# A change to a kernel

A Trainium2 kernel in raw Bass. Each change is traced through the code before it is run; then its result is given, and at the end why.

## The inputs

From the reference program:

~~~python
D_MODEL = 2048
BATCH = 1
SEQ = 256
DEPTH = 2
DEC_BATCH = 8
DEC_SEQ = 8
PAST_LEN = 2048
PAGE_SIZE = 128
N_EVEN = (DEPTH + 1) // 2
N_ODD = DEPTH // 2
NORM_EPS = 1e-5
NEG_INF = -1e30
SSD_INNER = D_MODEL
SSD_HEADDIM = 64
SSD_HEADS = SSD_INNER // SSD_HEADDIM
SSD_GROUPS = 4
SSD_STATE = 128
SSD_CONV = 4
SSD_CHUNK = 128
CONV_CH = SSD_INNER + 2 * SSD_GROUPS * SSD_STATE
SC_DIM = D_MODEL
SC_WIDTH = 3
EV_SPLITS = [SSD_INNER, CONV_CH, SSD_HEADS, SC_DIM, SC_DIM, SC_DIM, SC_DIM]
EV_IN = sum(EV_SPLITS)
EV_MIX = SSD_INNER + SC_DIM
ATT_HEADS = 16
KV_HEADS = 4
HEAD_DIM = 128
Q_PER_KV = ATT_HEADS // KV_HEADS
ATT_Q = ATT_HEADS * HEAD_DIM
ATT_KV = KV_HEADS * HEAD_DIM
ATT_IN = 2 * ATT_Q + 2 * ATT_KV
MOBA_BLOCK = 256
MOBA_TOPK = 3
MOBA_QCHUNK = 16
PAGES_PER_BLOCK = MOBA_BLOCK // PAGE_SIZE
N_MEM = 256
CA_HEADS = 4
CA_HEAD_DIM = 128
CA_W = CA_HEADS * CA_HEAD_DIM
kernel_name = 'hybrid_ssd_shortconv_moba_memxattn_step'
~~~

The reference program's inputs, by name, type and shape:

~~~text
x_prompt: float32 [1, 256, 2048]
x_sample: float32 [8, 8, 2048]
mem_prompt: float32 [1, 256, 2048]
cache_k: float32 [1, 160, 128, 4, 128]
cache_v: float32 [1, 160, 128, 4, 128]
page_table: int32 [8, 16]
state_conv: float32 [1, 8, 3, 3072]
state_ssm: float32 [1, 8, 32, 64, 128]
state_sc: float32 [1, 8, 2, 2048]
cache_mem_k: float32 [2, 8, 256, 4, 128]
cache_mem_v: float32 [2, 8, 256, 4, 128]
norm_mix_w: float32 [2, 2048]
norm_cross_w: float32 [2, 2048]
norm_mem_w: float32 [2, 2048]
final_norm_w: float32 [2048]
ev_w_in: float32 [1, 2048, 13344]
ev_conv_w: float32 [1, 4, 3072]
ev_conv_b: float32 [1, 3072]
ev_dt_bias: float32 [1, 32]
ev_a_log: float32 [1, 32]
ev_d_skip: float32 [1, 32]
ev_norm_w: float32 [1, 2048]
ev_sc_w: float32 [1, 3, 2048]
ev_w_out: float32 [1, 4096, 2048]
od_w_in: float32 [1, 2048, 5120]
od_w_out: float32 [1, 2048, 2048]
ca_w_q: float32 [2, 2048, 1024]
ca_w_kv: float32 [2, 2048, 1024]
ca_w_out: float32 [2, 512, 2048]
~~~

## The kernel

This version passes the check below. Parts that the changes do not touch are left out, as marked.

~~~python
from contextlib import ExitStack, contextmanager
import numpy as np
import concourse.bass as bass
from concourse import mybir
F32 = mybir.dt.float32
F32R = mybir.dt.float32r
I32 = mybir.dt.int32
ACT = mybir.ActivationFunctionType
ALU = mybir.AluOpType
AX = mybir.AxisListType
ds = bass.ds
D = 2048
KC = D // 128
# ... lines 14 to 34 left out
VA_MIX, VA_CROSS, VA_FIN, VA_EV, VA_MEM, VA_N = 0, 32, 64, 80, 96, 128
# ... lines 36 to 44 left out
    same = (np.arange(64)[:, None] // TS) == (np.arange(64)[None, :] // TS)
# ... lines 46 to 71 left out
class Trunk:
    def __init__(self, nc, d):
        self.nc, self.d = nc, d
        self.src, self.through = [], []
        self.tile_bank, self.prior = [], []
        self.held = []
    def sems(self, label, names):
        made = {n: self.nc.alloc_semaphore(name=f"{label}_{n}") for n in names}
        self.held.append(made)
        return made
    def retire(self, keep):
        gone = [m for m in self.held if all(m is not k for k in keep)]
        self.held = list(keep)
        self.nc.clear_and_free_semaphores([x for m in gone for x in m.values()])
    def at(self, name, kb, shape, dtype=F32):
# ... lines 87 to 101 left out
class Proj:
    def __init__(self, e, srcs, cols=128, ntok=T, banks=(0, 1, 2, 3)):
        self.e, self.ntok, self.slots = e, ntok, len(srcs)
        self.tps = cols // 128
        self.kch = KC // self.tps
        self.slot0, self.tile0 = len(e.src), len(e.tile_bank)
        self.tiles = self.slots * self.tps
        for i, s in enumerate(srcs):
            e.src.append((s, cols))
            e.through.append(self.tile0 + (i + 1) * self.tps)
        for t in range(self.tiles):
            b = banks[t % len(banks)]
            e.prior.append(max([i for i, x in enumerate(e.tile_bank) if x == b], default=None))
            e.tile_bank.append(b)
    def bank(self, t):
        return self.e.bank[self.e.tile_bank[self.tile0 + t]]
    def parts(self, pe, t, rhs, ready=None):
# ... lines 119 to 125 left out
        if e.prior[g] is not None:
# ... lines 127 to 147 left out
    def begin(self, pe, tiles, ks, rhs):
        e, n = self.e, self.slot0 + tiles[0] // self.tps
        pe.wait_ge(e.w_hi, n + 1)
        for t in tiles:
            if e.prior[self.tile0 + t] is not None:
# ... lines 153 to 162 left out
    def end(self, pe, tiles, ks, rhs):
        e = self.e
        for t in tiles:
            (hi, lo), out = self.halves(t), self.bank(t)[:, 0:self.ntok]
            for k in ks:
                for w, x in ((hi, rhs(k)[0]), (hi, rhs(k)[1]), (lo, rhs(k)[0])):
                    m = e.nc.tensor.matmul(out, w[:, k, :], x, start=False, stop=k == ks[-1] and w is lo, skip_group_check=True)
# ... lines 170 to 172 left out
class MemProj:
    def __init__(self, e, w):
        self.e = e
        self.slot0 = self.tile0 = len(e.tile_bank)
        wv = w.rearrange("(c p) n -> p c n", p=128)
        for i in range(8):
            half, g = divmod(i, 4)
            e.src.append((wv[:, 4 * g:4 * g + 4, 512 * half:512 * half + 512], 512))
            e.through.append(self.tile0 + i + 1)
            e.prior.append(None)
            e.tile_bank.append(2 * half + g % 2)
# ... lines 184 to 207 left out
class Chain:
    def __init__(self, sem):
        self.sem, self.n = sem, 0
# ... lines 211 to 214 left out
    def hold(self, eng, n=None):
        eng.wait_ge(self.sem, self.n if n is None else n)
class Fills:
    def __init__(self, e, s, banks):
        self.e, self.s, self.banks = e, s, banks
        self.items, self.nth, self.count = [], [], {"v": 0, "s": 0}
# ... lines 221 to 245 left out
class Opening:
# ... lines 247 to 250 left out
    def __init__(self, e, kv):
# ... lines 252 to 302 left out
    def pool(self, pool):
        e, s, d, f = self.e, self.s, self.e.d, self.f
        vec = [("norm_mix_w", 0, VA_MIX), ("norm_cross_w", 0, VA_CROSS),
               ("final_norm_w", 0, VA_FIN), ("ev_norm_w", 0, VA_EV),
               ("ev_conv_w", 1, VB_CW), ("ev_conv_b", 1, VB_CB), ("ev_sc_w", 2, 0)]
        for name, t, row in vec:
            a = d[name]
            if len(a.shape) > 1:
                a = a.rearrange("a b -> (a b)" if len(a.shape) == 2 else "a b c -> (a b c)")
            n = a.shape[0] // 128
            pool.dma_start(self.rows[row:row + n, t, :], a.rearrange("(r p) -> r p", p=128)).then_inc(s["rows_in"], 16)
        e.nc.gpsimd.memset(self.xr[TSA:128, 2, :], 0.0).then_inc(s["x_pad"], 1)
        w = d["ev_w_in"][0].rearrange("(c p) n -> p c n", p=128)[:, :, OFF_DT:OFF_DT + SSD_HEADS]
        pool.wait_ge(s["x_in"], 32)
        for i in range(2):
            pool.dma_start(self.wdt[i][:], w[:, KC // 2 * i:KC // 2 * i + KC // 2, :]).then_inc(s["dtw_in"], 16)
        def store(layer, half):
            pool.wait_ge(e.bank_free, self.kv[layer].tile0 + 4 * half + 4)
            pool.dma_start(d[("mem_k_o", "mem_v_o")[half]][layer, 0].rearrange("(t p) h n -> p t (h n)", p=128), self.kvrows[:, half]).then_inc(s["stored"], 16)
        store(0, 0)
        store(0, 1)
        pool.wait_ge(s["mem_lo"], 2 * KC)
        pool.dma_start(self.crows[0:24, :], d["state_conv"][0].rearrange("b j n -> (b j) n")).then_inc(s["conv_in"], 16)
        pool.wait_ge(s["x_lo"], KC)
        pool.dma_start(e.spill, e.xt[:].rearrange("p c t -> p (c t)")).then_inc(s["spilled"], 16)
        store(1, 0)
        pool.wait_ge(e.pe_tile, self.kv[1].tile0 + 8)
        pool.dma_start(self.srows[0:16, :], d["state_sc"][0].rearrange("b j n -> (b j) n")).then_inc(s["sc_in"], 16)
        store(1, 1)
# ... lines 332 to 346 left out
    def tensor(self, pe):
# ... lines 348 to 353 left out
        for i in range(16):
            layer, j = divmod(i, 8)
            if layer == 0 and j < 4:
                pe.wait_ge(s["mem_lo"], 4 * j + 4)
            if layer == 1 and j < 4:
                pe.wait_ge(s["mem_lo"], KC + 4 * j + 4)
            if layer and j % 4 == 0:
                pe.wait_ge(e.bank_free, self.kv[0].tile0 + j + 4)
            self.kv[layer].slot(pe, j, self.mem_split)
# ... lines 363 to 400 left out
    def mem_high(self, act, layer, c):
        e = self.e
        src = self.memt[:, c, :] if layer else e.bank[self.f.banks[self.mem[c // 2] % 3]][:, 256 * (c % 2):256 * (c % 2) + 256]
        e.nc.scalar.activation(self.mem_split[0][:, c, :], src, ACT.Copy,
                               scale=e.va[:, VA_MEM + KC * layer + c:VA_MEM + KC * layer + c + 1]).then_inc(self.s["mem_hi"], 1)
# ... lines 406 to 467 left out
    def mem_low(self, dve, layer, c):
        e, s, i = self.e, self.s, c // 2
        if layer == 0 and i == 0:
            dve.wait_ge(s["mem_hi_v"], c + 1)
        else:
            dve.wait_ge(s["mem_hi"], KC * layer + c - 1)
        if layer == 0 and c % 2 == 0:
            self.f.out_of(dve, self.mem[i])
        e.nc.vector.scalar_tensor_tensor(self.mem_split[1][:, c, :], self.memt[:, c, :], e.va[:, VA_MEM + KC * layer + c:VA_MEM + KC * layer + c + 1],
# ... lines 477 to 482 left out
    def rows_out(self, dve, layer, half):
        e, s = self.e, self.s
        self.kv[layer].done(dve, 4 * half + 3)
        if layer:
# ... lines 487 to 557 left out
class Conv:
    PAD = CW - 1 + TP + NB * (CW - 1 + TS)
    SEMS = ["zeroed", "hist", "step", "conv_done", "silu_done", "tails"]
    def __init__(self, e, p, opening):
        self.e, self.p, self.o = e, p, opening
        self.s = e.sems("conv", self.SEMS)
        self.pad = [e.at(f"conv_pad{i}", 182 + 1.375 * i, [128, self.PAD]) for i in range(2)]
        self.y = [e.at(f"conv_y{i}", 184.75 + 1.375 * i, [128, self.PAD]) for i in range(2)]
        self.chain = Chain(self.s["step"])
# ... lines 567 to 616 left out
class ShortConv:
    PAD = SCW - 1 + TP + NB * (SCW - 1 + TS)
    SEMS = ["zeroed", "hist", "step", "conv_done", "tails", "gate", "made"]
    def __init__(self, e, p, opening):
        self.e, self.p, self.o = e, p, opening
        self.s = e.sems("sc", self.SEMS)
        self.t1 = e.at("sc_c", 182, [128, T])
        self.pad = e.at("sc_pad", 183.25, [128, self.PAD])
        self.y = e.at("sc_y", 184.625, [128, self.PAD])
        self.u = e.at("sc_u", 186, [128, T])
        self.t2 = e.at("sc_gate", 187.25, [128, T])
        self.chain = Chain(self.s["step"])
# ... lines 629 to 706 left out
class Scan:
# ... lines 708 to 714 left out
    def __init__(self, e, opening, conv):
        nc = e.nc
        self.e, self.o, self.conv = e, opening, conv
        self.s = e.sems("scan", self.SEMS)
        ring = e.sems("scan", [f"s0_{k}{i}" for k in ("in", "stored") for i in range(4)])
        self.s0_in, self.s0_stored = [[ring[f"s0_{k}{i}"] for i in range(4)] for k in ("in", "stored")]
        self.chain = Chain(self.s["step"])
        H3 = [128, 3, SSD_HEADS]
        self.a, self.acs, self.dtd = e.at("scan_a", 200.375, H3)[:], e.at("scan_acs", 200.75, H3), e.at("scan_dtd", 201.125, H3)
        self.etot = e.at("scan_etot", 201.5, H3)
        self.etot_hp = e.at("scan_etot_hp", 201.875, [128, KC, NB])
        self.sp3 = e.at("scan_sums3", 202.375, [96, T], F32R)
        self.dhp = e.at("scan_dhp", 203.625, [128, KC])
        self.head = e.at("head_rows", 203.6875, [128, 2, SSD_HEADS])
        self.x, self.u, self.q, self.w = [e.at(f"softplus_{n}", 188 + 0.375 * i, H3) for i, n in enumerate("xuqw")]
        self.dec = e.at("scan_dec", 189.5, H3)
        self.th, self.th2 = e.at("sums_hi", 191, [96, T], F32R), e.at("sums_lo_r", 192.25, [96, T], F32R)
        self.tl = e.at("sums_lo", 193.5, [96, T])
        self.tot8 = e.at("batch_totals", 194.75, [SSD_HEADS, NB])
        self.sel = e.at("sel3", 194.875, [96, SSD_HEADS])
        self.spm, self.onesr = e.at("sums_by_head", 195.5, [96, 8, 128], F32R), e.at("ones_r", 199.5, [96, 128], F32R)
        self.drow = e.at("d_skip_row", 195.125, [128, SSD_HEADS])
        self.mx, self.ce = e.at("scan_mx", 4, [128, 8, 128]), e.at("scan_ce", 8, [128, 8, 128])
        self.s0 = [e.at(f"s0_{i}", 12 + 2 * i, [128, 4, 128]) for i in range(4)]
        self.s0t = [e.at(f"s0t_{i}", 20 + 2 * i, [128, 512]) for i in range(2)]
        self.xr, self.xd = e.at("scan_xr", 174, [128, 512]), e.at("scan_xd", 176, [128, 512])
        self.st, self.pst = e.at("scan_state", 178, [128, 512]), e.at("state_rows", 180, [128, 4, 128])
        self.bmk = e.at("b_masked", 188.5, [TSA, 4, 128])
        self.btok, self.cbm = e.at("scan_btok", 192.5, [128, 128]), e.at("scan_cbm", 193, [128, 128])
# ... lines 744 to 772 left out
    def pool(self, pool):
        s, d = self.s, self.e.d
        pool.wait_ge(self.o.s["spilled"], 16)
        def load(q):
            pool.dma_start(self.s0[q % 4][:], group_rows(d["state_ssm"], self.ORDER[q % NB])[q // NB]).then_inc(self.s0_in[q % 4], 16)
        for q in range(4):
            load(q)
        for g in range(GROUPS):
            pool.wait_ge(s["pst_out"], g + 1)
            pool.dma_start(group_rows(d["ssm_prompt_o"], 0)[g], self.pst[:]).then_inc(s["pst_stored"], 16)
            for i in range(NB):
                q = NB * g + i
                pool.wait_ge(s["new_out"], q + 1)
                pool.dma_start(group_rows(d["ssm_sample_o"], self.ORDER[i])[g], self.s0[q % 4][:]).then_inc(self.s0_stored[q % 4], 16)
                if q + 4 < NB * GROUPS:
                    pool.wait_ge(self.s0_stored[q % 4], 16 * (q // 4 + 1))
                    load(q + 4)
# ... lines 790 to 1110 left out
class Gate:
    SEMS = ["silu", "gated", "first", "squared", "added", "sums", "var", "std", "rstd", "normed", "y_hi", "y_lo", "ysc_hi", "ysc_lo",
            "xt_in", "step"]
    def __init__(self, e, p, scan, sc):
        self.e, self.p, self.scan, self.sc = e, p, scan, sc
        self.s = e.sems("gate", self.SEMS)
        self.rg = e.at("group_r", 144, [128, GROUPS, T])
        self.z = [e.at(f"gate_z{i}", 149 + 1.25 * i, [128, T]) for i in range(2)]
        self.sq = e.at("gate_sq", 151.5, [128, T])
        self.acc = e.at("gate_sums", 152.75, [128, T])
        self.ysc_split = [e.at("ysc_hi", 184, [128, KC, T], F32R), e.at("ysc_lo", 154, [128, KC, T], F32R)]
        self.y_split = [e.at("y_hi", 84, [128, KC, T], F32R), e.at("y_lo", 124, [128, KC, T], F32R)]
    def pool(self, pool):
        e = self.e
        pool.wait_ge(self.scan.s["joined"], 3 * GROUPS)
        pool.wait_ge(self.scan.s["incoming"], NB * GROUPS)
        pool.dma_start(e.xt[:].rearrange("p c t -> p (c t)"), e.spill).then_inc(self.s["xt_in"], 16)
    def scalar(self, act, t):
# ... lines 1129 to 1134 left out
        if t:
# ... lines 1136 to 1143 left out
            else:
                if c % 4 > 1:
                    act.wait_ge(s["added"], c - c // 4 - 1)
                a(self.sq[:], e.xbc(c), ACT.Square).then_inc(s["squared"], 1)
# ... lines 1148 to 1158 left out
    def vector_square(self, dve, c):
# ... lines 1160 to 1164 left out
        dve.wait_ge(s["squared"], n)
        if c % 4 > 1:
            dve.wait_ge(s["added"], n - 1)
        v.tensor_tensor(self.acc[:], self.acc[:], self.sq[:], ALU.add).then_inc(s["added"], 1)
    def vector_ysc(self, dve, c):
        e, s = self.e, self.s
        dve.wait_ge(s["ysc_hi"], c + 1)
        e.nc.vector.tensor_tensor(self.ysc_split[1][:, c, :], e.ysc[:, c, :], self.ysc_split[0][:, c, :].bitcast(F32),
                                  ALU.subtract).then_inc(s["ysc_lo"], 1)
    def sums(self, pe, g):
        e, s = self.e, self.s
        pe.wait_ge(s["added"], 3 * g + 3)
        pe.wait_ge(s["first"], g + 1)
        if g >= 2:
            pe.wait_ge(s["var"], g - 1)
        else:
            pe.wait_ge(self.scan.s["new_out"], NB * GROUPS)
        e.nc.tensor.matmul(e.bank[6 + g % 2][:, 0:T], e.ones, self.acc[:], start=True, stop=True).then_inc(s["sums"], 1)
    def variance(self, dve, g):
        e, s = self.e, self.s
        dve.wait_ge(s["sums"], g + 1)
        e.nc.vector.tensor_scalar(self.rg[:, g, :], e.bank[6 + g % 2][:, 0:T], 1.0 / 512, EPS, ALU.mult, ALU.add).then_inc(s["var"], 1)
    def root(self, act, g):
        s = self.s
        act.wait_ge(s["var"], g + 1)
        self.e.nc.scalar.activation(self.rg[:, g, :], self.rg[:, g, :], ACT.Sqrt).then_inc(s["std"], 1)
    def inverse(self, dve, g):
        s = self.s
        dve.wait_ge(s["std"], g + 1)
        self.e.nc.vector.reciprocal(self.rg[:, g, :], self.rg[:, g, :]).then_inc(s["rstd"], 1)
    def norm(self, dve, c):
        e, s = self.e, self.s
        dve.wait_ge(s["rstd"], c // 4 + 1)
        e.nc.vector.scalar_tensor_tensor(e.xbc(c), e.xbc(c), e.va[:, VA_EV + c:VA_EV + c + 1], self.rg[:, c // 4, :],
                                         ALU.mult, ALU.mult).then_inc(s["normed"], 1)
    def y_high(self, act, c):
        e, s = self.e, self.s
        act.wait_ge(s["normed"], c + 1)
        e.nc.scalar.activation(self.y_split[0][:, c, :], e.xbc(c), ACT.Copy).then_inc(s["y_hi"], 1)
    def y_low(self, dve, c):
        e, s = self.e, self.s
        dve.wait_ge(s["y_hi"], c + 1)
        e.nc.vector.tensor_tensor(self.y_split[1][:, c, :], e.xbc(c), self.y_split[0][:, c, :].bitcast(F32), ALU.subtract).then_inc(s["y_lo"], 1)
    def ysc_rhs(self, k):
        return self.ysc_split[0][:, k, :], self.ysc_split[1][:, k, :]
    def y_rhs(self, k):
        return self.y_split[0][:, k, :], self.y_split[1][:, k, :]
class TailRows:
    SEMS = ["turned", "out_v", "out_s", "stored"]
    def __init__(self, e, scan, conv, sc):
        self.e, self.scan, self.conv, self.sc = e, scan, conv, sc
        self.s = e.sems("tails", self.SEMS)
        self.rows = [e.at(f"tail_rows{i}", 174 + 2 * i, [27, 512]) for i in range(4)]
        self.f = Fills(e, self.s, (3, 4, 5))
        self.count = CCH // 4 + KC // 4
        for i in range(self.count):
            src, c, n = (e.tail, 4 * i, 27) if i < 6 else (e.sctail, 4 * (i - 6), 18)
            self.f.add("s", [(128 * a, src[:, c + a, :], 128, n) for a in range(4)], n, 512, self.rows[i % 4][0:n, :])
    def tensor(self, pe, i):
        if i == 0:
            pe.wait_ge(self.scan.s["pst_out"], GROUPS)
            pe.wait_ge(self.scan.s["s0t"], NB * GROUPS)
            pe.wait_ge(self.conv.s["tails"], CCH)
            pe.wait_ge(self.sc.s["tails"], KC)
        if i < self.count:
            self.f.tensor(pe, i)
    def scalar(self, act, i):
        if i == 0:
            act.wait_ge(self.scan.s["pst_stored"], 16 * GROUPS)
        if i < self.count:
            if i >= 4:
                act.wait_ge(self.s["stored"], 32 * (i - 3))
            self.f.copy(act, i)
    def pool(self, pool):
        d, s = self.e.d, self.s
        for i in range(self.count):
            self.f.out_of(pool, i)
            k = "conv" if i < 6 else "sc"
            cs = slice(512 * i, 512 * i + 512) if i < 6 else slice(512 * (i - 6), 512 * (i - 6) + 512)
            n, per = (3, 24) if i < 6 else (2, 16)
            pool.dma_start(d[f"{k}_prompt_o"][0, 0][:, cs], self.rows[i % 4][0:n, :]).then_inc(s["stored"], 16)
            pool.dma_start(d[f"{k}_sample_o"][0].rearrange("b j n -> (b j) n")[:, cs], self.rows[i % 4][n:n + per, :]).then_inc(s["stored"], 16)
# ... lines 1247 to 1253 stand in the diff
        self.s = e.sems(label, self.SEMS)
        self.sq = [e.at(f"{label}_sq{i}", sq_kb + 1.25 * i, [128, T]) for i in range(2)]
        if wcol is not None:
            self.split = [e.at(f"{label}_x_hi", 104, [128, KC, T], F32R), e.at(f"{label}_x_lo", 184, [128, KC, T], F32R)]
    def vector(self, dve, t):
        e, p = self.e, self.p
        p.done(dve, t)
        e.nc.vector.tensor_tensor(e.xt[:, t, :], e.xt[:, t, :], p.bank(t)[:, 0:T], ALU.add).then_inc(e.bank_free, 1)
    def scalar(self, act, t):
        e, s, a = self.e, self.s, self.e.nc.scalar.activation
        act.wait_ge(e.bank_free, self.p.tile0 + t + 1)
        if self.wcol is not None:
            a(self.split[0][:, t, :], e.xt[:, t, :], ACT.Copy, scale=e.va[:, self.wcol + t:self.wcol + t + 1]).then_inc(s["x_hi"], 1)
        if t >= 3:
            act.wait_ge(s["added"], t - 2)
        a(e.squares if t == 0 else self.sq[t % 2][:], e.xt[:, t, :], ACT.Square).then_inc(s["squared"], 1)
    def vector_split(self, dve, t):
        e, s, v = self.e, self.s, self.e.nc.vector
        if self.wcol is not None:
# ... lines 1273 to 1283 stand in the diff
        pe.wait_ge(self.s["x_lo"], k + 1)
    def norm_tensor(self, pe):
        e, s = self.e, self.s
        pe.wait_ge(s["added"], KC - 1)
        e.nc.tensor.matmul(e.bank[self.bank][:, 0:T], e.ones, e.squares, start=True, stop=True).then_inc(s["sums"], 1)
    def norm_var(self, dve):
        e, s = self.e, self.s
        dve.wait_ge(s["sums"], 1)
        e.nc.vector.tensor_scalar(e.r[:], e.bank[self.bank][:, 0:T], 1.0 / D, EPS, ALU.mult, ALU.add).then_inc(s["var"], 1)
    def norm_scalar(self, act):
        e, s = self.e, self.s
        act.wait_ge(s["var"], 1)
        e.nc.scalar.activation(e.r[:], e.r[:], ACT.Sqrt).then_inc(s["std"], 1)
    def norm_vector(self, dve):
        e, s = self.e, self.s
        dve.wait_ge(s["std"], 1)
        e.nc.vector.reciprocal(e.r[:], e.r[:]).then_inc(s["rstd"], 1)
        dve.wait_ge(s["rstd"], 1)
def program(e, kv, p_xbc, p_sc, p_z, p_evs, p_evy, later_layers):
    nc = e.nc
    o = Opening(e, kv)
    conv = Conv(e, p_xbc, o)
    sc = ShortConv(e, p_sc, o)
    scan = Scan(e, o, conv)
    gate = Gate(e, p_z, scan, sc)
    tails = TailRows(e, scan, conv, sc)
    res_s = Residual(e, "evs", p_evs, 149, normed=False)
    res = Residual(e, "evy", p_evy, 149, VA_CROSS)
    end = p_evy.slot0 + p_evy.slots
    join = e.sems("join", ["cleared", "y_stored"])
    e.y_stored = join["y_stored"]
    late = []
    with nc.Block() as block:
        @block.gpsimd
        def _(pool):
            o.pool(pool)
            scan.pool_early(pool)
            scan.pool(pool)
            gate.pool(pool)
            scan.pool_done(pool)
            tails.pool(pool)
            pool.wait_ge(o.s["stored"], 64)
            pool.wait_ge(e.pe_tile, p_evy.tile0 + 4)
            pool.wait_ge(e.w_hi, p_evy.slot0 + AHEAD + 4)
            pool.wait_ge(e.w_lo, p_evy.slot0 + AHEAD + 4)
            e.retire((res.s, join))
# ... lines 1330 to 1335 stand in the diff
        @block.sync
        def _(sp):
            o.sync(sp)
            for n in range(RAW, end + RAW):
                e.load(sp, n)
            sp.wait_ge(join["cleared"], 1)
            x0.sync(sp)
            moba.sync(sp)
            x1.sync(sp)
            last.sync(sp)
        @block.tensor
        def _(pe):
            o.tensor(pe)
            for j in range(CCH):
                p_xbc.tile(pe, j, e.a_rhs)
                o.tensor_late(pe, j)
                scan.tensor_early(pe, j)
            for j in range(4 * KC):
                for kind, g, a in scan.steps(j):
                    scan.tensor(pe, kind, g, a)
                p_sc.tile(pe, j, e.a_rhs)
            for j in range(KC):
                if j in (6, 10, 14):
                    gate.sums(pe, j // 4 - 1)
                p_z.tile(pe, j, e.a_rhs)
            for j in range(KC):
                if j == 2:
                    gate.sums(pe, 3)
                p_evs.tile(pe, j, gate.ysc_rhs, (lambda pe, k: pe.wait_ge(gate.s["ysc_lo"], k + 1)) if j == 0 else None)
                tails.tensor(pe, j)
            for j in range(KC):
                p_evy.tile(pe, j, gate.y_rhs, (lambda pe, k: pe.wait_ge(gate.s["y_lo"], k + 1)) if j == 0 else None)
            pe.wait_ge(join["cleared"], 1)
            x0.tensor_program(pe)
            moba.tensor_program(pe)
            x1.tensor_program(pe)
            last.tensor(pe, x1)
        @block.scalar
        def _(act):
            o.scalar(act)
            m = p_xbc.slot0
            for j in range(CCH):
                e.high(act, m + j + AHEAD)
                o.scalar_late(act, j)
                conv.scalar(act, j)
                scan.scalar_early(act, j)
            m = p_sc.slot0
            for j in range(4 * KC):
                e.high(act, m + j + AHEAD)
                if j == 0:
                    conv.scalar(act, CCH)
                sc.scalar(act, j - 1, conv)
                for kind, g, a in scan.steps(j):
                    scan.scalar(act, kind, g, a)
            m = p_z.slot0
            for j in range(KC):
                e.high(act, m + j + AHEAD)
                if j == 0:
                    sc.scalar(act, 4 * KC - 1, conv)
                gate.scalar(act, j)
                if j in (7, 11, 15):
                    gate.root(act, j // 4 - 1)
            m = p_evs.slot0
            for j in range(KC):
                e.high(act, m + j + AHEAD)
                if j == 0:
                    gate.scalar(act, KC)
                if j == 3:
                    gate.root(act, 3)
                if j == 0:
                    p_z.done(act, KC - 1)
                gate.y_high(act, j)
                if j:
                    tails.scalar(act, j - 1)
            m = p_evy.slot0
            for j in range(KC + 1):
                if j < KC:
                    e.high(act, m + j + AHEAD)
                if j == 1:
                    p_evs.done(act, KC - 1)
                if j:
                    res.scalar(act, j - 1)
            act.wait_ge(join["cleared"], 1)
            x0.scalar_program(act)
# ... lines 1420 to 1423 left out
        def _(dve):
            o.vector(dve)
            m = p_xbc.slot0
            for j in range(CCH):
                o.vector_late(dve, j)
                if j:
                    conv.vector(dve, j - 1)
                e.low(dve, m + j + AHEAD)
                scan.vector_early(dve, j)
            m = p_sc.slot0
            for j in range(4 * KC):
                if j == 0:
                    conv.vector(dve, CCH - 1)
                else:
                    sc.vector(dve, j - 1)
                e.low(dve, m + j + AHEAD)
                for kind, g, a in scan.steps(j):
                    scan.vector(dve, kind, g, a)
            m = p_z.slot0
            for j in range(KC):
                if j == 0:
                    sc.vector(dve, 4 * KC - 1)
                    sc.finish(dve, KC - 1)
                else:
                    gate.vector(dve, j - 1)
                e.low(dve, m + j + AHEAD)
                if j:
                    gate.vector_gate(dve, j - 1)
                gate.vector_ysc(dve, j)
                if j > 1:
                    gate.vector_square(dve, j - 2)
                if j in (7, 11, 15):
                    gate.variance(dve, j // 4 - 1)
                if j in (8, 12):
                    gate.inverse(dve, j // 4 - 2)
            m = p_evs.slot0
            for j in range(KC):
                if j == 0:
                    gate.vector(dve, KC - 1)
                else:
                    if j == 1:
                        dve.wait_ge(gate.s["xt_in"], 16)
                    res_s.vector(dve, j - 1)
                e.low(dve, m + j + AHEAD)
                if j == 0:
                    gate.vector_gate(dve, KC - 1)
                    gate.vector_square(dve, KC - 2)
                    gate.inverse(dve, 2)
                if j == 1:
                    gate.vector_square(dve, KC - 1)
                if j == 2:
                    gate.variance(dve, 3)
                if j == 4:
                    gate.inverse(dve, 3)
                gate.norm(dve, j)
                if j:
                    gate.y_low(dve, j - 1)
            m = p_evy.slot0
            for j in range(KC + 1):
                if j == 0:
                    res_s.vector(dve, KC - 1)
                    gate.y_low(dve, KC - 1)
                else:
                    res.vector(dve, j - 1)
                if j < KC:
                    e.low(dve, m + j + AHEAD)
                if j:
                    res.vector_split(dve, j - 1)
            dve.wait_ge(join["cleared"], 1)
            x0.vector_program(dve)
            moba.vector_program(dve)
            x1.vector_program(dve)
            last.vector(dve)
def weave(pe, parts, steps, run):
    for _ in range(12):
        next(parts, None)
    for step in steps:
        run(pe, step)
class Cross:
    SEMS = ["kr_in0", "kr_in1", "kr_in2", "vm_in", "v_in0", "v_in1", "v_in2", "turned", "turn_out", "zeroed", "q_out",
            "p_scores", "p_max", "p_exped", "p_recip", "p_probs", "scores", "negmax", "exped", "recips", "used", "o_rows", "o_turned",
            "tanh", "swish", "gated", "s_gated", "hi", "lo"]
# ... lines 1506 to 1512 stand in the diff
        self.qt, self.gt = e.at(f"{L}_q", 84, [128, CAH, T]), e.at(f"{L}_g", 89, [128, CAH, T])
        self.vm, self.km = e.at(f"{L}_vm", 94, [128, 2, 512]), e.at(f"{L}_km", 98, [128, CAH, NM])
        self.kt = [e.at(f"{L}_kt{b}", 124 + 4 * b, [128, CAH, NM]) for b in range(NB)]
        self.kr = [e.at(f"{L}_krows{i}", 156 + 4 * i, [128, 2, 512]) for i in range(3)]
        self.vr = [e.at(f"{L}_vrows{b}", kb, [128, 2, 512]) for b, kb in enumerate((168, 172, 176, 156, 160, 164, 124, 128))]
        self.qm = e.at(f"{L}_qm", 180, [128, NB, CAH, 32])
        self.p_, self.pt = e.at(f"{L}_p", 102, [128, 2, TP]), e.at(f"{L}_pt", 204, [128, 512])
        self.sp_, self.spt = e.at(f"{L}_sp", 132, [128, 2, NM]), e.at(f"{L}_spt", 134, [128, 512])
        self.orows = e.at(f"{L}_orows", 136, [128, 2, 512])
        self.split = [e.at(f"{L}_o_{p}", 140 + 5 * i, [128, CAH, T], F32R) for i, p in enumerate(("hi", "lo"))]
        self.th = [e.at(f"{L}_tanh{i}", kb, [128, T]) for i, kb in enumerate((26.5, 206.5))]
        self.nm1, self.den1, self.rec1, self.nm, self.den, self.rec = [
            e.at(f"{L}_{n}", 206 + 0.0625 * i, [128, 2]) for i, n in enumerate(("negmax1", "den1", "rec1", "negmax", "den", "rec"))]
        self.fill = {}
        for qr in range(32):
            for step in self.steps(qr):
                if step[0] in ("K", "pT", "pO", "XT", "OT"):
                    self.fill[step] = len(self.fill)
    def steps(self, qr):
        for t in range(2):
            if qr == 4 + t:
                yield "K", 0, t
            for b in range(NB):
                if qr == 6 + 2 * b + t:
                    yield "K", b + 1, t
        for h in range(CAH):
            if qr == 13 + 4 * h:
                yield "pO", h, 0
            if qr == 11 + 4 * h:
                yield "pT", h, 0
            if qr == 8 + 4 * h:
                yield "pS", h, 0
        for b, at in enumerate((18, 18, 19, 19, 20, 20, 21, 22)):
            if qr == at:
                yield "S", b, 0
        if qr == 24:
            yield "XT", 0, 0
        for b in range(NB):
            if qr == 26 + b // 4:
                yield "V", b, 0
        if qr == 29:
            yield "OT", 0, 0
            yield "OT", 1, 0
    def out_of(self, eng, key):
        eng.wait_ge(self.s["turn_out"], self.fill[key] + 1)
    def turned(self, eng, key):
        eng.wait_ge(self.s["turned"], self.fill[key] + 1)
    def turn_bank(self, pe, key):
        i = self.fill[key]
        if i >= 3:
            pe.wait_ge(self.s["turn_out"], i - 2)
        return self.e.bank[self.TN[i % 3]]
    def sync(self, sp):
        e, s, d, layer, m = self.e, self.s, self.e.d, self.layer, self.p.slot0
        rows = lambda a: a.rearrange("(t p) h n -> p t (h n)", p=128)
        def keys(c):
            if c >= 3:
                self.turned(sp, ("K", c - 3, 1))
            src = d["cache_mem_k"][layer, c - 1] if c else d["mem_k_o"][layer, 0]
            sp.dma_start(self.kr[c % 3][:], rows(src)).then_inc(self.kr_in[c % 3], 16)
        def values(b):
            if 3 <= b < 6:
                self.turned(sp, ("K", b + 3, 1))
            if b >= 6:
                sp.wait_ge(s["scores"], b - 5)
            sp.dma_start(self.vr[b][:], rows(d["cache_mem_v"][layer, b])).then_inc(s[f"v_in{min(b // 3, 2)}"], 16)
        sp.wait_ge(e.pe_tile, self.p.tile0)
        for c in range(3):
            keys(c)
        sp.dma_start(self.vm[:], rows(d["mem_v_o"][layer, 0])).then_inc(s["vm_in"], 16)
        for qr in range(32):
            if qr and qr % 4 == 0 and m + qr // 4 - 1 + RAW < len(e.src):
                e.load(sp, m + qr // 4 - 1 + RAW)
            for c in range(3, NB + 1):
                if qr == 2 * (c - 3) + 6:
                    keys(c)
            for b, at in ((0, 9), (1, 11), (2, 13), (3, 18), (6, 19), (7, 19), (4, 20), (5, 22)):
                if qr == at:
                    values(b)
        for n in range(m + 7 + RAW, min(m + 8 + self.po.slots + RAW, len(e.src))):
# ... lines 1593 to 1719 left out
    def zero(self, dve):
        dve.wait_ge(self.rin.s["added"], KC - 1)
# ... lines 1722 to 1781 left out
    def tensor_program(self, pe):
# ... lines 1783 to 1796 left out
        for t in range(po.tiles):
            if t >= po.tps:
                po.tile(pe, t, self.rhs)
            if self.final:
                self.final.after_tile(pe, t, self)
    def scalar_program(self, act):
        e, po, rin, res, m, last = self.e, self.po, self.rin, self.res, self.p.slot0, len(self.e.src)
# ... lines 1804 to 1827 left out
        for t in range(po.tiles + 1):
# ... lines 1829 to 1831 left out
            if t and self.final:
                if t == 6:
                    self.final.table(act)
                self.final.scalar_tile(act, t - 1)
            elif t:
                res.scalar(act, t - 1)
    def vector_program(self, dve):
        e, po, rin, res, m, last = self.e, self.po, self.rin, self.res, self.p.slot0, len(self.e.src)
# ... lines 1840 to 1877 left out
        for t in range(po.tiles + 2):
            if 1 <= t <= po.tiles:
                res.vector(dve, t - 1)
                if self.final and t == 5:
                    self.final.vector_start(dve)
                if self.final:
                    self.final.vector_tile(dve, t - 1)
# ... lines 1885 to 1887 left out
            if t > 1 and not self.final:
                res.vector_split(dve, t - 2)
class Moba:
# ... lines 1891 to 1896 left out
    def __init__(self, e, p_in, p_out, res_in):
        self.e, self.p, self.po, self.rin = e, p_in, p_out, res_in
        self.res = Residual(e, "odo", p_out, 179, VA_CROSS + KC)
# ... lines 1900 to 2021 left out
    def pool(self, pool):
        e, s, d = self.e, self.s, self.e.d
        pool.wait_ge(self.rin.s["x_lo"], KC)
        pool.dma_start(e.spill, e.xt[:].rearrange("p c t -> p (c t)")).then_inc(s["spilled"], 16)
        pool.dma_start(self.keys[:], d["c_keys"]).then_inc(s["tables_in"], 16)
        pool.dma_start(self.unit[:], d["c_unit"]).then_inc(s["tables_in"], 16)
        pool.wait_ge(s["spilled"], 16)
        e.nc.gpsimd.memset(self.pt_own[TSA:128, :], 0.0).then_inc(s["zeroed"], 1)
        e.nc.gpsimd.memset(self.vrows[TSA:128, 2, :], 0.0).then_inc(s["zeroed"], 1)
        pool.dma_start(self.own[:], d["c_own"].rearrange("p (b t) -> p b t", b=8)).then_inc(s["tables_in"], 16)
        pool.dma_start(self.dist[:], d["c_dist"].rearrange("p (r k) -> p r k", r=2)).then_inc(s["tables_in"], 16)
        def store_keys(n):
            self.out_of(pool, ("rows", self.order.index(16 + n), 0))
            pool.dma_start(d["k_prompt_o"][0, 0].rearrange("(t p) h c -> p t h c", p=128)[:, :, n, :], self.krows[n % 2][:, 0:2, :]).then_inc(s["rows_stored"], 16)
            pool.dma_start(d["k_sample_o"][0].rearrange("b t h c -> (b t) h c")[:, n, :], self.krows[n % 2][0:TSA, 2, :]).then_inc(s["rows_stored"], 16)
        store_keys(0)
        store_keys(1)
        pool.wait_ge(s["table_in"], 16)
        for Q in range(32):
            if Q == 2:
                store_keys(2)
                store_keys(3)
            if Q == 31:
                self.out_of(pool, ("rows", self.order.index(23), 0))
                pool.dma_start(d["v_prompt_o"][0, 0].rearrange("(t p) h c -> p t (h c)", p=128), self.vrows[:, 0:2, :]).then_inc(s["rows_stored"], 16)
                pool.dma_start(d["v_sample_o"][0].rearrange("b t h c -> (b t) (h c)"), self.vrows[0:TSA, 2, :]).then_inc(s["rows_stored"], 16)
            for bi in range(2 if Q < self.SHARED else 1):
                self.page(pool, "v", Q, bi, (s["v_used"], Q - 1) if Q >= 2 else None)
        self.out_of(pool, ("OT", 7, 0))
        pool.wait_ge(s["p_probs"], AH)
        pool.dma_start(e.xt[:].rearrange("p c t -> p (c t)"), e.spill).then_inc(s["xt_in"], 16)
        pool.wait_ge(s["rows_stored"], 16 * 10)
# ... lines 2054 to 2399 left out
    def scalar_program(self, act):
        e, rin, res, m, n = self.e, self.rin, self.res, self.p.slot0, len(self.order)
# ... lines 2402 to 2427 left out
        for j in range(KC + 1):
# ... lines 2429 to 2434 left out
            if j:
                res.scalar(act, j - 1)
    def vector_program(self, dve):
        e, rin, res, m, n = self.e, self.rin, self.res, self.p.slot0, len(self.order)
# ... lines 2439 to 2477 left out
        for j in range(KC + 1):
# ... lines 2479 to 2485 left out
            else:
                res.vector(dve, j - 1)
            if j < KC and m + n + j + AHEAD < len(e.src):
                e.low(dve, m + n + j + AHEAD)
            if j:
                res.vector_split(dve, j - 1)
class Final:
    SEMS = ["w_in", "cleared", "turned", "squared", "out", "tail_sq", "tail_add", "sums", "parts", "pre", "table", "var", "std", "recip",
# ... lines 2494 to 2499 left out
    def __init__(self, e, p_q, p_out):
        self.e, self.pq, self.po = e, p_q, p_out
        self.s = e.sems("final", self.SEMS)
        self.rows = e.at("y_rows", 100, [128, 3, D])
        self.w = e.at("y_w", 184, [128, D])
        self.junk = e.at("y_squares", 192, [128, 512])
        self.sq = [e.at(f"y_tile_squares{i}", 194 + 1.25 * i, [128, T]) for i in range(2)]
        self.part = e.at("y_parts", 197, [128, 3, 3])
        self.pre, self.r, self.one = [e.at(f"y_{n}", 197.25 + 0.0625 * i, [128, w]) for i, (n, w) in enumerate((("pre", 3), ("rstd", 3), ("one", 1)))]
    def size(self, u):
        return 128 if u < 2 else TSA
    def pool(self, pool):
        e, s, d = self.e, self.s, self.e.d
        pool.wait_ge(e.pe_tile, self.pq.tile0 + self.pq.tiles)
        pool.dma_start(self.w[:], d["final_norm_w"].unsqueeze(0).to_broadcast([128, D])).then_inc(s["w_in"], 16)
    def turn(self, pe, c, cross):
# ... lines 2516 to 2520 left out
        elif q == 0:
            pe.wait_ge(s["out"], 3 * g)
            pe.wait_ge(s["squared"], 3 * g)
# ... lines 2524 to 2535 left out
    def scalar_tile(self, act, t):
        e, s, a = self.e, self.s, self.e.nc.scalar.activation
        if t >= 12:
# ... lines 2539 to 2541 left out
            a(e.squares if t == 12 else self.sq[t % 2][:], e.xt[:, t, :], ACT.Square).then_inc(s["tail_sq"], 1)
        if t in self.OUT_AFTER:
            g = self.OUT_AFTER[t]
            act.wait_ge(s["turned"], 4 * g + 4)
            for i, u in enumerate((0, 2, 1)):
                if u == 1:
                    act.wait_ge(s["out"], 3 * g + 1)
                if 3 * g + i:
                    act.wait_ge(s["squared"], 3 * g + i)
                n = self.size(u)
                a(self.junk[0:n, :], e.bank[self.BANKS[u]][0:n, :], ACT.Square, accum_out=self.part[0:n, u, g:g + 1]).then_inc(s["squared"], 1)
# ... lines 2553 to 2557 left out
    def vector_tile(self, dve, t):
        e, s, v = self.e, self.s, self.e.nc.vector
        if t >= 14:
# ... lines 2561 to 2563 left out
            v.tensor_tensor(e.squares, e.squares, self.sq[(t - 1) % 2][:], ALU.add).then_inc(s["tail_add"], 1)
        if t in self.OUT_AFTER:
# ... lines 2566 to 2569 left out
            for i, u in enumerate((1, 0, 2)):
                if i:
                    dve.wait_ge(s["squared"], 3 * g + i)
                n, cs = self.size(u), slice(512 * g, 512 * g + 512)
                v.tensor_tensor(self.rows[0:n, u, cs], e.bank[self.BANKS[u]][0:n, :], self.w[0:n, cs], ALU.mult).then_inc(s["out"], 1)
    def tensor(self, pe, cross):
        e, s = self.e, self.s
        self.turn(pe, 14, cross)
        for i, (x, name, n) in enumerate(((e.squares, "tail_add", 2), (self.sq[1][:], "tail_sq", 4))):
# ... lines 2579 to 2584 left out
    def vector(self, dve):
        e, s, v = self.e, self.s, self.e.nc.vector
        dve.wait_ge(s["squared"], 9)
# ... lines 2588 to 2627 left out
def build(nc, d):
    e = Trunk(nc, d)
    with ExitStack() as ctx:
# ... lines 2631 to 2635 left out
        token_sums = e.at("squares", 24, [128, T])
        e.squares = token_sums[:]
# ... lines 2638 to 2650 left out
        sem = lambda n: ctx.enter_context(nc.semaphore(n))
# ... lines 2652 to 2668 left out
        def later_layers(res):
            x0 = Cross(e, 0, p_xq[0], p_xo[0], res, VA_MIX + KC)
            moba = Moba(e, p_od, p_odo, x0.res)
            last = Final(e, p_xq[1], p_xo[1])
            x1 = Cross(e, 1, p_xq[1], p_xo[1], moba.res, None, last)
            return x0, moba, x1, last
# ... lines 2675 to 2697 left out
~~~

## The check

Each version is built for the chip and then run in the instruction-level simulator with its race detector on. The run must end, and the outputs must be finite and agree with the reference within bounds. A version can fail by a data race, a semaphore race, a deadlock, NaN or inf, wrong values, a read of memory that it has not written, or a refusal by the build. The simulator fills memory that was never written with NaN and refuses most reads of bytes that still belong to an earlier tile.

## Change 1, to the kernel above

~~~diff
--- before.py
+++ after.py
@@ -1247,7 +1247,8 @@
             pool.wait_ge(s["stored"], 32 * (i + 1))
 class Residual:
     SEMS = ["squared", "added", "x_hi", "x_lo", "sums", "var", "std", "rstd"]
-    def __init__(self, e, label, p, sq_kb, wcol=None, sums_bank=7, normed=True):
+    def __init__(self, e, label, p, sq_kb, wcol=None, sums_bank=7, normed=True, pooled=False):
+        self.pooled = pooled
         self.e, self.p, self.wcol, self.bank = e, p, wcol, sums_bank
         if not normed:
             return
@@ -1273,11 +1274,18 @@
             dve.wait_ge(s["x_hi"], t + 1)
             v.scalar_tensor_tensor(self.split[1][:, t, :], e.xt[:, t, :], e.va[:, self.wcol + t:self.wcol + t + 1],
                                    self.split[0][:, t, :].bitcast(F32), ALU.mult, ALU.subtract).then_inc(s["x_lo"], 1)
-        if t:
+        if t and not self.pooled:
             dve.wait_ge(s["squared"], t + 1)
             if t > 1:
                 dve.wait_ge(s["added"], t - 1)
             v.tensor_tensor(e.squares, e.squares, self.sq[t % 2][:], ALU.add).then_inc(s["added"], 1)
+    def pool(self, pool):
+        e, s = self.e, self.s
+        for t in range(1, KC):
+            pool.wait_ge(s["squared"], t + 1)
+            if t > 1:
+                pool.wait_ge(s["added"], t - 1)
+            e.nc.gpsimd.tensor_tensor(e.squares, e.squares, self.sq[t % 2][:], ALU.add).then_inc(s["added"], 1)
     def rhs(self, k):
         return self.split[0][:, k, :], self.split[1][:, k, :]
     def ready(self, pe, k):
@@ -1330,6 +1338,7 @@
             pool.sem_inc(join["cleared"], 1)
             late.extend(later_layers(res))
             x0, moba, x1, last = late
+            x0.res.pool(pool)
             moba.pool(pool)
             last.pool(pool)
         x0, moba, x1, last = late
@@ -1506,7 +1515,7 @@
     TN, PS, SS, OUT = (3, 4, 5), 2, 6, (7, 2)
     def __init__(self, e, layer, p_q, p_out, res_in, wcol, final=None):
         self.e, self.layer, self.p, self.po, self.rin, self.final = e, layer, p_q, p_out, res_in, final
-        self.res = Residual(e, f"xo{layer}", p_out, 152.5, wcol, normed=final is None)
+        self.res = Residual(e, f"xo{layer}", p_out, 152.5, wcol, normed=final is None, pooled=layer == 0)
         L = f"x{layer}"
         self.s = e.sems(L, self.SEMS)
         self.kr_in = [self.s[f"kr_in{i}"] for i in range(3)]
~~~

### Trace

1. The hunks.
- Hunk 1: `Residual.__init__` gains `pooled=False`, stored as `self.pooled`.
- Hunk 2: `vector_split` skips the add when pooled. A new `pool` method runs the same adds on GpSimd for t = 1..15. It touches `e.squares`, `self.sq[t % 2]` and the semaphores `squared` and `added`.
- Hunk 3: `x0.res.pool(pool)` goes on the GpSimd stream after `sem_inc(join["cleared"], 1)` and before `moba.pool(pool)`.
- Hunk 4: the "xo0" residual gets `pooled=True`; "xo1" does not.

2. Which objects change. Only `x0.res` is pooled. It is built with `normed=final is None`, and x0 has no `final`, so `self.s` and `self.sq` exist. `self.pooled` is set before the early `return`, so `res_s` and `x1.res` carry the attribute as False. `x0` is bound by `x0, moba, x1, last = late` one line above the new call.

3. Operand legality. `e.squares` is `token_sums[:]` at 24 KiB, shape [128, T], fp32 by the default of `at`. `sq[0]` is at 152.5 KiB and `sq[1]` at 153.75 KiB, also [128, T] fp32. All three are in SBUF. The Trainium skill, GPSIMD Engine Reference, bars only PSUM for this engine and describes an fp32 `tensor_tensor` add on it. It also says the shared SBUF interface is contended with VectorE, which costs time. No buffer is added.

4. Read after write, ScalarE to GpSimd. The writer is `a(e.squares if t == 0 else self.sq[t % 2][:], e.xt[:, t, :], ACT.Square).then_inc(s["squared"], 1)`, so `squared` equals t + 1 once square t is complete.
- t = 1: waits `squared >= 2`, reads `e.squares` (square 0) and `sq[1]` (square 1). `added` becomes 1.
- t = 2: waits `squared >= 3` and `added >= 1`, reads `sq[0]` (square 2). `added` becomes 2.
- t = 8: waits `squared >= 9` and `added >= 7`, reads `sq[0]`.
- t = 15: waits `squared >= 16` and `added >= 14`, reads `sq[1]`. `added` becomes 15.

The first reads of both `sq` tiles, under the names `xo0_sq0` and `xo0_sq1`, follow ScalarE's writes.

5. Does the count reach 16? `Cross.scalar_program` calls `res.scalar(act, t - 1)` for t = 1..`po.tiles`. The construction of `p_xo` is left out. The consumer `pe.wait_ge(s["added"], KC - 1)` needs 15 adds, and the old loop `res.vector_split(dve, t - 2)` gave `po.tiles - 1` of them. `e.xt[:, t, :]` has KC = 16 chunks. Together these give `po.tiles` = 16, and `range(1, KC)` gives the same 15 adds.

6. GpSimd against itself. Add t reads and writes `e.squares`, which add t − 1 wrote. The same skill page warns that consecutive Pool instructions form no barrier between the cores. `pool.wait_ge(s["added"], t - 1)` waits on the completion increment of add t − 1, and add 1 has no earlier add to wait for.

7. Write after read on `sq`. Square t overwrites `sq[t % 2]`, last read by add t − 2. `if t >= 3: act.wait_ge(s["added"], t - 2)` guards this: square 3 waits `added >= 1`, and square 15 waits `added >= 13`. Add k brings `added` to k whichever engine runs it. GpSimd is now the sole incrementer of `added` for xo0, in a chain, so each wait value is met by one increment only.

8. Waits removed from VectorE. They are `squared >= t + 1` and `added >= t - 1`. Did later VectorE work lean on them?
- The covered ScalarE accesses are reads of `e.xt[:, t, :]` and writes of `sq` and `e.squares`. VectorE no longer touches the latter two inside this residual.
- `res.vector(dve, t - 1)` writes a different chunk of `e.xt` on each trip, and ScalarE reads it only after `act.wait_ge(e.bank_free, self.p.tile0 + t + 1)`.
- The read of `self.split[0]` keeps `dve.wait_ge(s["x_hi"], t + 1)`.
- After the loop, VectorE formerly knew all 16 squares were done. It now knows `x_hi >= 16` directly, which says nothing of square 15. `norm_var` waits `sums >= 1`, the matmul behind it waits `added >= 15`, and add 15 waits `squared >= 16`, so the full order returns there.
- The Moba VectorE lines between those points are left out, so an early write there into 152.5–155 KiB cannot be traced.

9. Later users on other engines.
- `norm_tensor` reads `e.squares` after `added >= 15`.
- The next writer of `e.squares` is square 0 of `moba.res`. It needs the `p_odo` tile 0 matmuls and a `bank_free` count; the placement of `rin.norm_tensor` on TensorE is left out but is not altered by the diff.
- In `Moba.pool`, the old opening `x_lo >= KC` covered adds up to 14 at best. GpSimd now arrives there having waited `squared >= 16` and `added >= 14` and having issued add 15, so it knows at least as much as before.
- Its DMAs into `keys`, `unit`, `own` and `dist` have addresses in omitted lines. The later reload of `e.xt` now stands behind `squared >= 16` on the same stream.
- `Cross.zero` waits on `self.rin.s["added"]`, which is `evy` for x0 and `odo` for x1. Neither is pooled.

10. Deadlock. GpSimd now blocks until xo0's squares appear. Does anything those squares need come from GpSimd later in its stream?
- `sem_inc(join["cleared"], 1)` is issued before the new loop, so the other four engines are released.
- Cross has no pool program in the stream, and its DMAs are on `sp`.
- The first line of `moba.pool` is `pool.wait_ge(self.rin.s["x_lo"], KC)` with `rin = x0.res`. In the passing code nothing in `moba.pool` or `last.pool` ran before the last split, so x0's tiles 0..15 depend on none of it.
- Square t needs `bank_free` from `res.vector` on VectorE and `added >= t - 2` from GpSimd. Add t − 2 needs square t − 2, which is earlier on ScalarE. VectorE needs `x_hi`, which is issued before the `added` wait of the same trip.
- Square 15 follows `x_hi` number 16 with only `added >= 13` in between.

Every edge points to an earlier trip, so no cycle forms.

11. Semaphore clearing. `e.retire((res.s, join))` runs before `later_layers(res)` allocates the xo0 semaphores. The first GpSimd increment needs `squared >= 2`, which ScalarE reaches only after `act.wait_ge(join["cleared"], 1)`. The last increment, 15, is waited on by TensorE in `norm_tensor`.

12. Values. The sum order is unchanged (square 0 + square 1 + … + square 15), with fp32 operands.

13. Weighing. No fault follows from the printed lines. The riskiest new access is the in-place GpSimd add on `e.squares` with `sq[t % 2]`. It is closed by `pool.wait_ge(s["squared"], t + 1)`, `pool.wait_ge(s["added"], t - 1)` and `act.wait_ge(s["added"], t - 2)`. The remaining risk is a race between add 15 or the last squares and an early Moba VectorE write in omitted lines, now that VectorE has lost its `squared` waits. The forecast is a pass.

Verdict before the run: it passes the check (chance of passing: 80 in 100).

### Result

The version failed with a data race.

~~~text
RaceCondition: Serialization hazard (Pool instruction with Q7 core 4 writing SBUF partitions 64-79 then Pool instruction with Q7 core 0 writing SBUF partitions 64-79): the earlier instruction is Pool instruction #130 and engine Pool is only synchronized with Pool instructions through #129 when the current instruction issues; two Q7 cores both reading, or both writing, the same 16 SBUF partitions at the same time can corrupt data and hang the Pool engine (seen on trn2 hardware). Make the Pool engine wait for the earlier instruction's completion before it issues the current one.
Earlier instruction:
I-570 :  PL TensorTensor wait:S[xo0_added]>=14 out=[dt.float32@squares_54_set:[[320, 128], [1, 320]]] in=[dt.float32@squares_54_set:[[320, 128], [1, 320]], dt.float32@xo0_sq1_377_set:[[320, 128], [1, 320]]] op=AluOpType.add  update:S[xo0_added]++1
Current instruction:
I-576 :  PL Memset wait:S[moba_spilled]>=16 out=[dt.float32@ms_pt_own_449_set+8192:[[128, 64], [1, 128]]] mode=Const constant=0  update:S[moba_zeroed]++1
~~~

## Trying a fix

The message sets Pool instruction #130, the add with `xo0_added>=14`, against the memset of `ms_pt_own`. That add is t = 15, the last trip of the new loop in `Residual.pool`. It spans 128 partitions, so its core 4 writes 64-79. The memset `self.pt_own[TSA:128, :]` starts at partition 64, so its core 0 writes 64-79. Each add is waited for only by the add after the next line's `pool.wait_ge(s["added"], t - 1)`; add 15 has no successor. In `Moba.pool`, the waits `x_lo >= KC` and `spilled >= 16` say nothing of it, so GpSimd knows only #129. The call `x0.res.pool(pool)` set this off. A repair can make GpSimd wait for `added` 15. The end of `Residual.pool` is best: whatever GpSimd work follows is covered, the second memset included.

~~~diff
--- before.py
+++ after.py
@@ -1287,4 +1287,5 @@
                 pool.wait_ge(s["added"], t - 1)
             e.nc.gpsimd.tensor_tensor(e.squares, e.squares, self.sq[t % 2][:], ALU.add).then_inc(s["added"], 1)
+        pool.wait_ge(s["added"], KC - 1)
     def rhs(self, k):
         return self.split[0][:, k, :], self.split[1][:, k, :]
~~~

Adds 1 to 15 each raise `added` once, so the wait for 15 is met by add 15 itself and cannot deadlock. The memsets and every later GpSimd instruction then issue after all adds are complete. The remaining risk is a second fault hidden behind the first: left-out Moba lines on VectorE or `sp` may reuse 152.5 to 155 KiB on the strength of `x_lo`, which no longer implies the adds. A pass is more likely than not. Chance of passing: 77 in 100.

The patched version passed the check.

The run confirms that the wait closes the reported hazard, and the check found no second fault; it was not run on a chip. The patch cures the fault. It also orders the issue of the spill and table DMAs after add 15, which the hazard does not ask for; a wait just before the first Moba memset would be narrower. "Only" holds for GpSimd alone, where add t is waited for by add t + 1: ScalarE and TensorE also wait on `added`. `x_lo` 16 still implies `added >= 12`.

## Why change 1 failed

The message gives the rule: two Q7 cores may not both read, or both write, the same 16 partitions at once, even in different tensors. Cores are counted from the operand's start partition. Before the change, the last printed GpSimd compute before these lines was the `x_pad` memset, which also starts at `TSA`, so core and partitions matched. The message reports corruption and hangs seen on trn2.

The trace in hindsight. Step 9 stopped short: GpSimd arrives at `Moba.pool` "having issued add 15, so it knows at least as much as before". That holds for what GpSimd has waited for, but issued is not completed, and the step compared only knowledge of other engines' work. It listed the DMAs of `Moba.pool` and passed over the two `gpsimd.memset` lines, the next compute instructions on the same engine.

Step 6 cited the no-barrier warning but applied it only between adds on `e.squares`. The tensors differ, so seeing the fault also needed the partition-level rule that the message states.

Step 11 noted that TensorE waits for increment 15 without asking whether GpSimd does. Step 13 then called the GpSimd add closed by three waits, none of which makes GpSimd wait for add 15. Its "No fault follows from the printed lines" was false: add 15 and the memset of `self.pt_own[TSA:128, :]` are both printed, with no wait for add 15 between them. The last line of step 10, "Every edge points to an earlier trip", is false too: add t needs square t of its own trip. There is still no cycle, because `res.vector`, `x_hi`, the square and the add follow one another within a trip. The residual risk in step 13, an early Moba VectorE write, was not reported; the patched version leaves those VectorE waits removed and passed the check.

To carry over. When compute is moved onto GpSimd, look at the GpSimd compute instructions around the moved ones, before the first and after the last. Check that a wait, direct or through another semaphore, or an explicit drain orders each pair that needs it by completion. This matters even for an unrelated tensor when two instructions start at different partitions and both read, or both write, the same partitions.
